# Rebalancing the low-part residual work between GpSimd and VectorE ahead of the expert blocks, and moving the first block's gather preparation later

A Trainium2 kernel in raw Bass, reviewed for correctness before it was run.

## The reference

~~~python
import jax, jax.numpy as jnp
from jax import lax
import numpy as np
D_MODEL = 1024
BATCH = 1
SEQ = 512
DEPTH = 2
CHUNK = 64
N_MEM = 256
SB_HEADS = 8
SB_HEAD_DIM = 64
SB_WIDTH = SB_HEADS * SB_HEAD_DIM
SB_BLOCK = 128
CV_WIDTH = D_MODEL // 2
CV_KERNEL = 31
SC_WIDTH = D_MODEL // 2
SC_KERNEL = 3
N_BRANCH = 3
OFF_SB = 0
OFF_CV = OFF_SB + 3 * SB_WIDTH
OFF_SC = OFF_CV + 2 * CV_WIDTH
OFF_GATE = OFF_SC + 3 * SC_WIDTH
IN_WIDTH = OFF_GATE + N_BRANCH * D_MODEL
XA_HEADS = 4
XA_HEAD_DIM = D_MODEL // XA_HEADS
PEER_HEADS = 8
N_KEYS = 128
N_EXPERTS = N_KEYS * N_KEYS
PEER_KEY_DIM = 128
PEER_TOPK = 16
PEER_BLOCK = 128
kernel_name = "hybrid_sb_conformer_shortconv_peer_block"
def rmsnorm(x, g, eps=1e-6):
    xf = x.astype(jnp.float32)
    y = xf * lax.rsqrt(jnp.mean(xf * xf, axis=-1, keepdims=True) + eps)
    return (y * g.astype(jnp.float32)).astype(x.dtype)
def layernorm(x, g, b, eps=1e-5):
    xf = x.astype(jnp.float32)
    mu = jnp.mean(xf, axis=-1, keepdims=True)
    var = jnp.mean(jnp.square(xf - mu), axis=-1, keepdims=True)
    y = (xf - mu) * lax.rsqrt(var + eps)
    return (y * g.astype(jnp.float32) + b.astype(jnp.float32)).astype(x.dtype)
def causal_depthwise_conv(x, w):
    k, c = w.shape
    return lax.conv_general_dilated(
        x, w[:, None, :], window_strides=(1,), padding=[(k - 1, 0)],
        dimension_numbers=("NWC", "WIO", "NWC"), feature_group_count=c)
def stick_breaking_attention(q, k, v):
    q = q.transpose(0, 2, 1, 3)
    k = k.transpose(0, 2, 1, 3)
    v = v.transpose(0, 2, 1, 3)
    seq = q.shape[2]
    scale = SB_HEAD_DIM ** -0.5
    outs = []
    for i in range(seq // SB_BLOCK):
        lo, hi = i * SB_BLOCK, (i + 1) * SB_BLOCK
        qb, kb, vb = q[:, :, lo:hi], k[:, :, :hi], v[:, :, :hi]
        z = jnp.einsum("bhqd,bhkd->bhqk", qb, kb).astype(jnp.float32) * scale
        t_pos = lo + jnp.arange(SB_BLOCK)
        s_pos = jnp.arange(hi)
        mask = s_pos[None, :] < t_pos[:, None]
        log_beta = jax.nn.log_sigmoid(z)
        log_keep = jnp.where(mask, log_beta - z, 0.0)
        after = lax.cumsum(log_keep, axis=3, reverse=True) - log_keep
        a = jnp.where(mask, jnp.exp(log_beta + after), 0.0)
        outs.append(jnp.einsum("bhqk,bhkd->bhqd", a.astype(vb.dtype), vb))
    o = jnp.concatenate(outs, axis=2)
    return o.transpose(0, 2, 1, 3)
def hybrid_mixer(xn, w_in, conv_dw_w, conv_dw_b, conv_ln_g, conv_ln_b, sc_w, w_branch, b_gate, w_out):
    bsz, seq, _ = xn.shape
    p = xn @ w_in
    qkv = p[..., OFF_SB:OFF_CV].reshape(bsz, seq, 3, SB_HEADS, SB_HEAD_DIM)
    y_sb = stick_breaking_attention(qkv[:, :, 0], qkv[:, :, 1], qkv[:, :, 2]).reshape(bsz, seq, SB_WIDTH)
    cv_val, cv_gate = jnp.split(p[..., OFF_CV:OFF_SC], 2, axis=-1)
    u = cv_val * jax.nn.sigmoid(cv_gate)
    u = causal_depthwise_conv(u, conv_dw_w) + conv_dw_b
    y_cv = jax.nn.silu(layernorm(u, conv_ln_g, conv_ln_b))
    g_b, g_c, x_in = jnp.split(p[..., OFF_SC:OFF_GATE], 3, axis=-1)
    y_sc = g_b * causal_depthwise_conv(g_c * x_in, sc_w)
    branches = jnp.stack([y_sb, y_cv, y_sc], axis=2)
    proj = jnp.einsum("bsnc,ncd->bsnd", branches, w_branch)
    gates = jax.nn.sigmoid((p[..., OFF_GATE:] + b_gate).reshape(bsz, seq, N_BRANCH, D_MODEL))
    merged = jnp.sum(gates * proj, axis=2)
    return merged @ w_out
def memory_cross_attention(hn, mem, g_mem, wq, wkv, wo):
    bsz, seq, _ = hn.shape
    n_mem = mem.shape[1]
    q = (hn @ wq).reshape(bsz, seq, XA_HEADS, XA_HEAD_DIM)
    kv = (rmsnorm(mem, g_mem) @ wkv).reshape(bsz, n_mem, 2, XA_HEADS, XA_HEAD_DIM)
    k, v = kv[:, :, 0], kv[:, :, 1]
    s = jnp.einsum("bshd,bmhd->bhsm", q, k).astype(jnp.float32) * (XA_HEAD_DIM ** -0.5)
    a = jax.nn.softmax(s, axis=-1).astype(v.dtype)
    o = jnp.einsum("bhsm,bmhd->bshd", a, v).reshape(bsz, seq, D_MODEL)
    return o @ wo
def peer_ffn(hn, wq, sub_keys, u, v):
    bsz, seq, d = hn.shape
    q = (hn @ wq).reshape(bsz, seq, PEER_HEADS, 2, PEER_KEY_DIM)
    sc = jnp.einsum("bshpc,hpnc->bshpn", q, sub_keys).astype(jnp.float32)
    v1, i1 = lax.top_k(sc[..., 0, :], PEER_TOPK)
    v2, i2 = lax.top_k(sc[..., 1, :], PEER_TOPK)
    cand = (v1[..., :, None] + v2[..., None, :]).reshape(bsz, seq, PEER_HEADS, PEER_TOPK * PEER_TOPK)
    top, ci = lax.top_k(cand, PEER_TOPK)
    e1 = jnp.take_along_axis(i1, ci // PEER_TOPK, axis=-1)
    e2 = jnp.take_along_axis(i2, ci % PEER_TOPK, axis=-1)
    idx = e1 * N_KEYS + e2
    g = jax.nn.softmax(top, axis=-1).astype(hn.dtype)
    n_tok = bsz * seq
    n_sel = PEER_HEADS * PEER_TOPK
    xt = hn.reshape(n_tok // PEER_BLOCK, PEER_BLOCK, d)
    it = idx.reshape(n_tok // PEER_BLOCK, PEER_BLOCK, n_sel)
    gt = g.reshape(n_tok // PEER_BLOCK, PEER_BLOCK, n_sel)
    def block(args):
        xb, ib, gb = args
        a = jnp.einsum("td,ted->te", xb, u[ib])
        w = gb * jax.nn.gelu(a, approximate=False)
        return jnp.einsum("te,ted->td", w, v[ib])
    return lax.map(block, (xt, it, gt)).reshape(bsz, seq, d)
def setup_inputs(seed: int = 0) -> dict:
    key = jax.random.key(seed)
    ks = jax.random.split(key, 24)
    f32 = jnp.float32
    nrm = lambda k, shape, s: jax.random.normal(k, shape, f32) * s
    gain = lambda k, shape: 1.0 + 0.01 * jax.random.normal(k, shape, f32)
    L, D = DEPTH, D_MODEL
    return {
        "x": jax.random.normal(ks[0], (BATCH, SEQ, D), f32),
        "mem": jax.random.normal(ks[1], (BATCH, N_MEM, D), f32),
        "norm_mix_g": gain(ks[2], (L, D)),
        "w_in": nrm(ks[3], (L, D, IN_WIDTH), D ** -0.5),
        "conv_dw_w": nrm(ks[4], (L, CV_KERNEL, CV_WIDTH), CV_KERNEL ** -0.5),
        "conv_dw_b": nrm(ks[5], (L, CV_WIDTH), 0.01),
        "conv_ln_g": gain(ks[6], (L, CV_WIDTH)),
        "conv_ln_b": nrm(ks[7], (L, CV_WIDTH), 0.01),
        "sc_w": nrm(ks[8], (L, SC_KERNEL, SC_WIDTH), SC_KERNEL ** -0.5),
        "w_branch": nrm(ks[9], (L, N_BRANCH, SB_WIDTH, D), SB_WIDTH ** -0.5),
        "b_gate": nrm(ks[10], (L, N_BRANCH * D), 0.01),
        "w_out": nrm(ks[11], (L, D, D), D ** -0.5),
        "norm_xa_g": gain(ks[12], (L, D)),
        "norm_mem_g": gain(ks[13], (L, D)),
        "xa_wq": nrm(ks[14], (L, D, D), D ** -0.5),
        "xa_wkv": nrm(ks[15], (L, D, 2 * D), D ** -0.5),
        "xa_wo": nrm(ks[16], (L, D, D), D ** -0.5),
        "norm_ffn_g": gain(ks[17], (L, D)),
        "peer_wq": nrm(ks[18], (L, D, PEER_HEADS * 2 * PEER_KEY_DIM), D ** -0.5),
        "peer_keys": nrm(ks[19], (L, PEER_HEADS, 2, N_KEYS, PEER_KEY_DIM), PEER_KEY_DIM ** -0.5),
        "peer_u": nrm(ks[20], (L, N_EXPERTS, D), D ** -0.5),
        "peer_v": nrm(ks[21], (L, N_EXPERTS, D), PEER_HEADS ** -0.5),
        "final_g": gain(ks[22], (D,)),
    }
def reference(x, mem, norm_mix_g, w_in, conv_dw_w, conv_dw_b, conv_ln_g, conv_ln_b, sc_w,
              w_branch, b_gate, w_out, norm_xa_g, norm_mem_g, xa_wq, xa_wkv, xa_wo,
              norm_ffn_g, peer_wq, peer_keys, peer_u, peer_v, final_g):
    h = x
    for l in range(DEPTH):
        h = h + hybrid_mixer(rmsnorm(h, norm_mix_g[l]), w_in[l], conv_dw_w[l], conv_dw_b[l],
                             conv_ln_g[l], conv_ln_b[l], sc_w[l], w_branch[l], b_gate[l], w_out[l])
        h = h + memory_cross_attention(rmsnorm(h, norm_xa_g[l]), mem, norm_mem_g[l],
                                       xa_wq[l], xa_wkv[l], xa_wo[l])
        h = h + peer_ffn(rmsnorm(h, norm_ffn_g[l]), peer_wq[l], peer_keys[l], peer_u[l], peer_v[l])
    return rmsnorm(h, final_g)
_drawn_inputs = setup_inputs
def setup_inputs(seed=0):
    import zlib
    import numpy as np
    out = dict(_drawn_inputs(seed))
    spreads = {}
    factors = {'conv_ln_g': 3.082,
     'conv_ln_b': 3.306,
     'b_gate': 3.616,
     'norm_xa_g': 5.547,
     'norm_mem_g': 4.755,
     'final_g': 31.926,
     'norm_ffn_g': 3.615}
    for name, (base, spread) in spreads.items():
        noise = np.random.default_rng([zlib.crc32(name.encode()), seed]).standard_normal(out[name].shape)
        drawn = base * np.exp(spread * noise) if base else spread * noise
        out[name] = __import__('jax').numpy.asarray(drawn.astype(out[name].dtype))
    for name, factor in factors.items():
        out[name] = (out[name] * factor).astype(out[name].dtype)
    return out
~~~

## The kernel before

This version passed the check below.

Parts that the change does not touch are left out, as marked.

~~~python
from contextlib import ExitStack
import concourse.bass as bass
from concourse import mybir
P = 128
T = 512
D = 1024
KC = D // P
LAYERS = 2
TB = T // P
N_MEM = 256
MB = N_MEM // P
SB_TILES = 4
SB_HEADS = 8
CV_TAPS = 31
SC_TAPS = 3
XA_HEADS = 4
XA_DH = D // XA_HEADS
PH = 8
LISTS = 2 * PH
NK = 128
TOPK = 16
SEL = PH * TOPK
NEG = -3.0e38
PAR, PAR_COLS = {}, 0
# ... lines 25 to 29 left out
GT = P
DT = T - GT
DB = DT // P
FRONT = 12 + 8 + 12
BACK = 8 + 16 + 8 + 8 + 16
GATES = 3 * KC
PAIRS = NK // 2
FIRST = FRONT // 4 + KC + BACK // 4
GROUPS = P // 16
HALVES = 2 * GROUPS
LEAD = 11
BLOCK = HALVES + 1
EARLY = PAIRS
HELD = 2
STORED = EARLY - HELD
assert LEAD % 2 and LEAD + DB * BLOCK + 2 == EARLY
SELS_OF = (1, 1, 2)
SEL_EARLY = sum(SELS_OF) * HALVES
GB = 4
QUAD = 8
STEPS = 16
SELS = (SEL - SEL_EARLY) // (PAIRS // STEPS)
assert SEL_EARLY % GB == 0 and SELS % GB == 0
USES = FIRST + 4 * PAIRS // 4
G1 = FRONT // 4 + KC
FR = FRONT // 4 - 1
ROUNDED = [FR + KC - 1 + 8 + USES - FIRST] * 3 + [FR + 8 + USES - FIRST]
STREAM = 4 * PAIRS
HROWS = 16
ROUNDS = 2 * KC
# ... lines 60 to 63 left out
ACT = mybir.ActivationFunctionType
ALU = mybir.AluOpType
AX = mybir.AxisListType
ZW = [T - P * sb for sb in range(TB)]
ZO = [0, 512, 1024, 896]
ZCOLS = sum(ZW)
CONSTS = ("ident", "ones", "negones", "tri", "iota", "negmask", "steps")
SEGS = ((0, 1, 16), (1, 2, 8), (3, 4, 4), (7, 8, 2), (15, 1, 1))
ROW_START = [16 * g + r * w for g, (_, n, w) in enumerate(SEGS) for r in range(n)]
CAND = sum(n * w for _, n, w in SEGS)
assert len(ROW_START) == TOPK and all((i + 1) * (w + 1) > TOPK for f, n, w in SEGS for i in range(f, f + n))
def build_trunk(nc, xT, memT, par_d, const_d, front_d, gates_d, branch_d, back_d, keys_d, expert_d, up_rows, down_rows, outT):
    gate_d = nc.dram_tensor("gate_table", (DB * GROUPS, P, NK, 16), F32, kind="Internal").ap()
    early_d = nc.dram_tensor("early_gelu", (2 * EARLY, P, DT), F32, kind="Internal").ap()
    ctx = ExitStack()
    with ctx:
        def sem(name):
            return ctx.enter_context(nc.semaphore(name))
# ... lines 82 to 88 left out
        SLOT = [0, 1024, 2048, 3072]
        RING = 3 * 1024 + 1536
        RAW = region(RING * 4)
        raw = place("raw", RAW, [RING], F32)
        WHI, WLO = region(RING * 4), region(RING * 4)
        whi = place("whi", WHI, [RING], F32R)
        wlo = place("wlo", WLO, [RING], F32R)
        TAIL = 4 * 1024 * 4
# ... lines 97 to 99 left out
        XHI, XLO = region(KC * T * 4), region(KC * T * 4)
        xhi = place("xhi", XHI, [KC, T], F32R)
        xlo = place("xlo", XLO, [KC, T], F32R)
        xtok = place("xtok", XHI, [KC, T], F32)[:, :, 0:GT]
        acc = place("acc", XLO, [KC, T], F32)[:, :, 0:GT]
        E = region(24 * T * 4)
        bhi = place("bhi", E, [12, T], F32R)
# ... lines 107 to 116 left out
        F = region(16 * T * 4)
# ... lines 118 to 130 left out
        S = E + 65536 + 4096
# ... lines 132 to 136 left out
        accd = place("accd", S, [DB, D], F32)
        ubuf = place("ubuf", E + 32768, [GB, KC, GT], F32)
        vbuf = place("vbuf", E + 49152, [GB, KC, GT], F32)
        keys = place("keys", E, [LISTS, NK], F32)
        gidx = place("gidx", E + 65536, [SEL], U32)
        gsel = place("gsel", E + 65536 + 512, [SEL], F32)
        weighted = place("weighted", E + 65536 + 1024, [2, DT], F32)
        early_even = (weighted[:, 0, :], weighted[:, 1, :])
# ... lines 145 to 160 left out
        SQ = region(4 * T * 4)
# ... lines 162 to 169 left out
        UP = region(SB_TILES * (T + 30) * 4 + (T + 2) * 4)
# ... lines 171 to 178 left out
        ps = ctx.enter_context(nc.psum_tensor("ps", [P, 8, T], F32))
# ... lines 180 to 192 left out
        OUT_BANK = (0, 1, 2, 4, 6, 3, 5, 0)
# ... lines 194 to 233 left out
        act_loaded = [sem(f"act_loaded{k}") for k in range(2)]
        xt_turned, xtok_hi, gidx_ready = sem("xt_turned"), sem("xtok_hi"), sem("gidx_ready")
        u_loaded = [sem(f"u_loaded{k}") for k in range(GB)]
        v_loaded = [sem(f"v_loaded{k}") for k in range(GB)]
# ... lines 238 to 241 left out
        NORMS = 4 * KC
        zps = ps[:, 4:7, :].rearrange("p a b -> p (a b)")
        @block.sync
        def _(sp_):
# ... lines 246 to 253 left out
            with eng.Fori(0, LAYERS) as L:
# ... lines 255 to 265 left out
                XB = (BACK - LISTS) // 4
# ... lines 267 to 271 left out
                lay = eng.snap(L * 1)
                eng.wait_ge(h_ready, (L + 1) * ROUNDS)
                eng.dma_start(keys[:, :, :], keys_d[lay]).then_inc(keys_loaded, 16)
                with eng.Fori(1, LISTS // 4) as i:
                    for s in range(4):
                        feed(s, L, i + (G1 + XB), L * BACK + i * 4 + (s + BACK - LISTS), back_d)
                def stream(n):
                    feed(n % 4, L, FIRST + n // 4, L * STREAM + n, expert_d)
                def store_early(i):
                    for m in range(2):
                        eng.wait_ge(early_ready[m], L * EARLY + (i + 1))
                        eng.dma_start(early_d[2 * (i + HELD) + m], early(i, m)).then_inc(early_stored[2 * (i % 2) + m], 16)
                def store_gates(y):
                    eng.wait_ge(g_copied, L * (DB * P // 4) + (4 * y + 4))
                    eng.dma_start(gate_d[y], gbuf[:, y % 2, :, :]).then_inc(g_stored[y % 2], 16)
                for n in range(4):
                    stream(n)
                for i in range(EARLY):
                    for m in range(2):
                        stream(2 * i + 4 + m)
                    b, k = divmod(i - LEAD - 3, BLOCK)
                    if i >= LEAD + 3 and k < HALVES and k % 2 == 0:
                        store_gates(b * GROUPS + k // 2)
                    if 1 <= i <= STORED:
                        store_early(i - 1)
                for s in range(4):
                    eng.wait_ge(early_stored[s], (L + 1) * (STORED // 2 * 16))
                eng.nop(nofuse=True)
                with eng.Fori(0, PAIRS // 2 - 1) as k:
                    for s in range(4):
                        feed(s, L, k + (FIRST + PAIRS // 2 + 1), L * STREAM + k * 4 + (2 * PAIRS + 4 + s), expert_d)
            eng.wait_ge(out_ready, KC)
            eng.dma_start(outT, h[:, :, :]).then_inc(out_stored, 16)
            eng.wait_ge(out_stored, 16)
        @block.gpsimd
        def _(pool):
            eng = nc.gpsimd
            def cut(s, L, use, width=1024):
                a, b = SLOT[s], SLOT[s] + width
                pool.wait_ge(loaded[s], (L * USES + use + 1) * 16)
                pool.wait_ge(used[s], L * USES + use)
                pool.nop(nofuse=True)
                eng.tensor_copy(whi[:, a:b], raw[:, a:b])
                pool.drain()
                eng.tensor_tensor(wlo[:, a:b], raw[:, a:b], whi[:, a:b].bitcast(F32), ALU.subtract).then_inc(split[s], 1)
            def low(s, L, count):
                a, b = SLOT[s], SLOT[s] + 1024
                pool.wait_ge(rounded[s], L * ROUNDED[s] + count)
                eng.tensor_tensor(wlo[:, a:b], raw[:, a:b], whi[:, a:b].bitcast(F32), ALU.subtract).then_inc(split[s], 1)
            def lows(L, n, done):
                with pool.Fori(0, n) as i:
                    for s in range(4):
                        low(s, L, i + (FR + (KC - 1 if s < 3 else 0) + done + 1))
            with pool.Fori(0, LAYERS) as L:
                def low_up(n):
                    low(n % 4, L, FR + (KC - 1 if n % 4 < 3 else 0) + 8 + n // 4 + 1)
                for s in range(4):
                    cut(s, L, L * 0)
                for s in range(3):
                    cut(s, L, FRONT // 4)
                cut(3, L, FRONT // 4, width=1536)
                with pool.Fori(1, KC) as i:
                    for s in range(3):
                        low(s, L, i + FR)
                    cut(3, L, i + FRONT // 4, width=1536)
                with pool.Fori(G1, G1 + 4) as i:
                    for s in range(4):
                        cut(s, L, i)
                lows(L, 5, 0)
                with pool.Fori(G1 + 9, G1 + 11) as i:
                    for s in range(4):
                        cut(s, L, i)
                lows(L, 6, 5)
                def up_row(e):
                    if e >= GB:
                        pool.wait_ge(dot_done, L * SEL + (e - GB + 1))
                    pool.nop(nofuse=True)
                    eng.indirect_dma_start(ubuf[:, e % GB, :, :].rearrange("p a b -> p (a b)"), None, up_rows,
                                           bass.IndirectOffsetOnAxis(ap=gidx[:, e:e + 1], axis=0)).then_inc(u_loaded[e % GB], 16)
                def down_row(e):
                    if e >= GB:
                        pool.wait_ge(axpy_done, L * SEL + (e - GB + 1))
                    pool.nop(nofuse=True)
                    eng.indirect_dma_start(vbuf[:, e % GB, :, :].rearrange("p a b -> p (a b)"), None, down_rows,
                                           bass.IndirectOffsetOnAxis(ap=gidx[:, e:e + 1], axis=0)).then_inc(v_loaded[e % GB], 16)
                pool.wait_ge(gidx_ready, L + 1)
                for e in range(GB):
                    up_row(e)
                for e in range(GB):
                    down_row(e)
                old = range(0)
                for count in [n for n in SELS_OF for _ in range(HALVES)] + [(SEL - SEL_EARLY) // PAIRS] * PAIRS + [0]:
                    new = range(old.stop, old.stop + count)
                    for e in new:
                        if e + GB < SEL:
                            up_row(e + GB)
                    for e in old:
                        if e + GB < SEL:
                            down_row(e + GB)
                    old = new
        @block.scalar
        def _(act):
            A = nc.scalar.activation
            eps6, eps5 = small[:, 0:1], small[:, 1:2]
            def panel(s, L, use):
                act.wait_ge(used[s], L * USES + use + 1)
            def round_panel(s, L, use):
                act.wait_ge(loaded[s], (L * USES + use + 1) * 16)
                A(whi[:, SLOT[s]:SLOT[s] + 1024], raw[:, SLOT[s]:SLOT[s] + 1024], ACT.Copy).then_inc(rounded[s], 1)
            def norm(L, k, src, w, hi, final=None, summed=False):
                for c in range(KC):
                    n = k * KC + c
                    if final is not None:
                        act.wait_ge(h_final, final + c + 1)
                    act.wait_ge(sq_used, L * NORMS + (n - 1 if n >= 2 else 0))
                    A(sq[:, c % 2, 0:w], src(c), ACT.Square).then_inc(sq_ready, 1)
                if summed:
                    act.wait_ge(sums_done, L * 2 + k)
                else:
                    act.wait_ge(sq_used, L * NORMS + (k + 1) * KC)
                A(std[:, 0:w], ps[:, 7, 0:w], ACT.Sqrt, scale=1.0 / D, bias=eps6).then_inc(std_ready, 1)
                for c in range(KC if hi is not None else 0):
                    norm_hi(L, k, w, hi, c)
            def norm_hi(L, k, w, hi, c):
                act.wait_ge(xf_ready, L * NORMS + k * KC + c + 1)
                A(hi[:, c, :], xf[:, c % 2, 0:w], ACT.Copy).then_inc(xhi_ready, 1)
            def load_gates(j, q, y0, y1):
                at = act.snap(j * (2 * STEPS) + QUAD * q)
                act.dma_start(gtile[q % 2][:, y0:y1, :, :], gate_d[y0:y1, :, bass.ds(at, QUAD), :].rearrange("h p a t -> p h a t")).then_inc(gt_loaded[q % 2], 16)
            def gates_stored(L, n):
                for s in range(2):
                    act.wait_ge(g_stored[s], (L * (DB * GROUPS // 2) + n) * 16)
                act.nop(nofuse=True)
            def load_acts(j, r):
                at = act.snap(j * (2 * STEPS) + 2 * r)
                act.dma_start(act_e[:, r % 2, :, :], early_d[bass.ds(at, 2)].rearrange("a p t -> p a t")).then_inc(act_loaded[r % 2], 16)
            act.wait_ge(consts_ready, 4)
            act.wait_ge(x_loaded, 16)
            with act.Fori(0, LAYERS) as L:
                act.wait_ge(par_loaded, (L + 1) * 16)
                norm(L, 0, lambda c: h[:, c, :], T, xhi, L * KC)
                for i in range(12):
                    panel(i % 4, L, i // 4)
                    A((qT, kT, vT)[i // 4][:, i % 4, :], ps[:, i % 4, :], ACT.Copy, scale=0.125 if i < 4 else 1.0).then_inc(qkv_copied, 1)
                    round_panel(i % 4, L, i // 4 + 1)
                for b in range(TB):
                    act.wait_ge(vt_done, L * TB + b + 1)
                    A(vtok[:, b, :], ps[:, 4 + b, :], ACT.Copy).then_inc(vt_copied, 1)
                def cv(ct):
                    n = 2 * ct + 1
                    panel(n % 4, L, 3 + n // 4)
                    act.wait_ge(cv_u, L * SB_TILES + max(0, ct - 1))
                    A(xf[:, ct % 2, :], ps[:, n % 4, :], ACT.Sigmoid).then_inc(cv_sig, 1)
                def next_panel(n):
                    panel(n % 4, L, 3 + n // 4)
                    round_panel(n % 4, L, 4 + n // 4)
                def sc_copy(ct):
                    n = 8 + 3 * ct + 1
                    panel(n % 4, L, 3 + n // 4)
                    act.wait_ge(sc_cx, L * SB_TILES + ct)
                    A(sc_c[:, :], ps[:, n % 4, :], ACT.Copy).then_inc(sc_copied, 1)
                def sc_hi(ct):
                    act.wait_ge(sc_y, L * SB_TILES + ct + 1)
                    A(bhi[:, 8 + ct, :], yt[:, ct % 2, :], ACT.Copy).then_inc(shi_ready, 1)
                for hd in range(SB_HEADS):
                    n = L * SB_HEADS + hd + 1
                    act.wait_ge(z_done, n)
                    A(soft[:, :], zps[:, 0:ZCOLS], ACT.Abs)
                    act.drain()
                    A(soft[:, :], soft[:, :], ACT.Exp, scale=-1.0)
                    act.drain()
# ... lines 443 to 580 left out
                def coef(e, j=0):
# ... lines 582 to 584 left out
                    at = act.snap(j * SELS + (L * 0 + e))
                    A(coef_col(e), gelu_col(e), ACT.Copy, scale=gsel[:, bass.ds(at, 1)]).then_inc(coef_ready, 1)
                for i in range(LEAD):
                    early_pair(i)
                    if i == 1:
                        act.wait_ge(xt_turned, L * 2 + 1)
                        A(xtok, ps[:, 0:2, :].rearrange("p a (b n) -> p (a b) n", n=GT), ACT.Copy).then_inc(xtok_hi, 1)
                    if i == 5 or i == LEAD - 2:
                        pick_weights(int(i > 5))
# ... lines 594 to 664 left out
        def _(dve):
            V = nc.vector
            TT, TS, STT = V.tensor_tensor, V.tensor_scalar, V.scalar_tensor_tensor
# ... lines 668 to 698 left out
            def sum_squares(L, k, w):
                for c in range(1, KC):
                    if c > 1:
                        drain()
                    dve.wait_ge(sq_ready, L * NORMS + k * KC + c + 1)
                    TT(std[:, 0:w], sq[:, 0, 0:w] if c == 1 else std[:, 0:w], sq[:, c % 2, 0:w], ALU.add).then_inc(sq_used, 2 if c == 1 else 1)
            V.memset(small[:, 0:1], 1e-6).then_inc(consts_ready, 1)
            V.memset(small[:, 1:2], 1e-5).then_inc(consts_ready, 1)
# ... lines 707 to 716 left out
            with dve.Fori(0, LAYERS) as L:
# ... lines 718 to 728 left out
                def taps(ct, lo, hi):
                    for k in range(lo, hi):
                        drain()
                        w = pc("cw", ct * CV_TAPS + k)
                        if k == 0:
                            ins = TS(conv[:, ct, :], upad[:, ct, 0:T], w, pc("cb", ct), ALU.mult, ALU.add)
                        else:
                            ins = STT(out=conv[:, ct, :], in0=upad[:, ct, k:k + T], scalar=w, in1=conv[:, ct, :], op0=ALU.mult, op1=ALU.add)
                    if hi == CV_TAPS:
                        ins.then_inc(conv_ready, 1)
                def sc(ct):
# ... lines 740 to 745 left out
                    for k in range(1, SC_TAPS):
                        drain()
                        STT(out=sc_o[:, :], in0=cpad[:, k:k + T], scalar=pc("scw", ct * SC_TAPS + k), in1=sc_o[:, :], op0=ALU.mult, op1=ALU.add)
                    drain()
                    TT(yt[:, ct % 2, :], ps[:, b0 % 4, :], sc_o[:, :], ALU.mult).then_inc(sc_y, 1)
# ... lines 751 to 753 left out
                for hd in range(SB_HEADS):
                    dve.wait_ge(ln_ready, L * SB_HEADS + hd + 1)
                    STT(out=sp[:, :], in0=zps[:, 0:ZCOLS], scalar=0.0, in1=soft[:, :], op0=ALU.max, op1=ALU.add).then_inc(sp_ready, 1)
                    front_low(12 + 2 * hd + 4)
                    if hd == 5:
# ... lines 759 to 778 left out
                for ct in range(SB_TILES):
                    STT(out=conv[:, ct, :], in0=ps[:, 6, :], scalar=-1.0 / (SB_TILES * P), in1=conv[:, ct, :],
                        op0=ALU.mult, op1=ALU.add).then_inc(dev_ready, 1)
                dve.wait_ge(ln_std, L + 1)
                V.reciprocal(std[:, :], std[:, :])
# ... lines 784 to 790 left out
                def merge(dt, order, last, bank=(3, 4, 5), first=False):
                    total = share(first, 0)
                    for n, b in enumerate(order):
# ... lines 794 to 799 left out
                        if n:
                            drain()
                            TT(total, total, share(first, b), ALU.add)
                    drain()
                    V.tensor_copy(mghi[:, dt, :], total)
# ... lines 805 to 810 left out
                def residual(use, part=range(KC)):
                    for i in part:
                        panel(i % 4, L, use + i // 4)
                        TT(h[:, i, :], h[:, i, :], ps[:, i % 4, :], ALU.add).then_inc(h_ready, 1)
                sum_squares(L, 1, N_MEM)
                residual(G1, range(0, 4))
# ... lines 817 to 843 left out
                def pick(t, k):
                    picks = picks2[t % 2]
                    drain()
                    two = slice(k // 4 * 2 * TOPK, (k // 4 * 2 + 2) * TOPK)
                    if k % 4 == 0:
                        v = vals[:, t, k // 4 * 4:k // 4 * 4 + 4, :].rearrange("p (h q) j -> p q h j", q=2)
                        for g, (first, n, w) in enumerate(SEGS):
                            TT(cand[:, k // 2:k // 2 + 2, 16 * g:16 * g + n * w].rearrange("p h (i j) -> p h i j", i=n),
                               v[:, 0, :, first:first + n].unsqueeze(3).to_broadcast([P, 2, n, w]),
                               v[:, 1, :, 0:w].unsqueeze(2).to_broadcast([P, 2, n, w]), ALU.add)
                        TT(dinds[:, :, :], inds[:, t, k:k + 4, 1:1 + TOPK], inds[:, t, k:k + 4, 0:TOPK], ALU.subtract)
                        drain()
                    if k % 4 < 2:
                        hd = k // 4 * 2 + k % 4
                        a, z = slice(hd * TOPK, hd * TOPK + 8), slice(hd * TOPK + 8, (hd + 1) * TOPK)
                        V.max(picks[:, a], cand[:, hd, :])
                        drain()
                        V.max_index(rank[:, 0, a], picks[:, a], cand[:, hd, :])
                        V.match_replace(cand[:, hd, :], picks[:, a], cand[:, hd, :], NEG)
                        drain()
                        V.max(picks[:, z], cand[:, hd, :])
                        drain()
                        V.max_index(rank[:, 0, z], picks[:, z], cand[:, hd, :])
                        return
                    l4 = lookup[:, :, :, :].rearrange("p q (h k) j -> p q h k j", h=2)
                    i4 = dinds[:, :, :].rearrange("p (h q) j -> p q h j", q=2)
                    def chosen(q):
                        TT(l4[:, q], l4[:, q], i4[:, q].unsqueeze(2).to_broadcast([P, 2, TOPK, TOPK]), ALU.mult)
                    if k % 4 == 2:
                        TT(rank[:, 1, two], rank[:, 0, two], four.to_broadcast([P, 2 * TOPK]), ALU.logical_shift_right)
                        drain()
                        TT(rank[:, 1, two], fifteen.to_broadcast([P, 2 * TOPK]), rank[:, 1, two], ALU.logical_shift_right)
                        drain()
                        TT(rank[:, 1, two], rank[:, 0, two], rank[:, 1, two], ALU.bitwise_and)
                        drain()
                        TT(lookup[:, :, :, :], rank[:, :, two].unsqueeze(3).to_broadcast([P, 2, 2 * TOPK, TOPK]),
                           cst("steps", 2 * TOPK).rearrange("p (q j) -> p q j", q=2).unsqueeze(2).to_broadcast([P, 2, 2 * TOPK, TOPK]), ALU.is_ge)
                        drain()
                        chosen(0)
                    else:
                        chosen(1)
                        drain()
                        V.tensor_reduce(eidx[:, 0:2, two], lookup[:, :, :, :], AX.X, ALU.add)
                def pick_gaps(t):
                    p3 = picks2[t % 2][:, :].rearrange("p (h k) -> p h k", k=TOPK)
                    V.tensor_copy(small[:, 40:48], p3[:, :, 0])
                    drain()
                    TT(p3, p3, small[:, 40:48].unsqueeze(2).to_broadcast([P, PH, TOPK]), ALU.subtract).then_inc(pick_diff, 1)
                def pick_shares(t, out):
                    p3 = picks2[t % 2][:, :].rearrange("p (h k) -> p h k", k=TOPK)
                    dve.wait_ge(pick_exp, L * TB + t + 1)
                    V.tensor_reduce(small[:, 48:56], p3, AX.X, ALU.add)
                    drain()
                    V.reciprocal(small[:, 40:48], small[:, 48:56])
                    drain()
                    return TT(out.rearrange("p (h k) -> p h k", k=TOPK), p3,
                              small[:, 40:48].unsqueeze(2).to_broadcast([P, PH, TOPK]), ALU.mult)
                V.memset(inds[:, :, :, 0:1], 0)
                drain()
                for l in range(LISTS):
                    hold(score_done, L * LISTS + l + 1)
                    scores = [ps[:, 4 + l % 4, tb * NK:(tb + 1) * NK] for tb in range(TB)]
                    for tb in range(TB):
                        V.max(vals[:, tb, l, 0:8], scores[tb])
                    drain()
                    for tb in range(TB):
                        V.match_replace(rest[:, tb, :], vals[:, tb, l, 0:8], scores[tb], NEG)
                    for tb in range(TB):
                        V.max_index(inds[:, tb, l, 1:9], vals[:, tb, l, 0:8], scores[tb]).then_inc(score_used, 1)
                    drain()
                    for tb in range(TB):
                        V.max(vals[:, tb, l, 8:16], rest[:, tb, :])
                    drain()
                    for tb in range(TB):
                        V.max_index(inds[:, tb, l, 9:17], vals[:, tb, l, 8:16], rest[:, tb, :])
                    drain()
                    if 4 <= l < 12:
                        pick(0, l - 4)
                def dot(e):
                    dve.wait_ge(u_loaded[e % GB], (L * (SEL // GB) + e // GB + 1) * 16)
                    V.tensor_tensor_reduce(out=ubuf[:, e % GB, :, :], in0=ubuf[:, e % GB, :, :], in1=xtok, scale=1.0, scalar=0.0,
                                           op0=ALU.mult, op1=ALU.add, accum_out=dot_col(e)).then_inc(dot_done, 1)
                def axpy(e):
                    dve.wait_ge(v_loaded[e % GB], (L * (SEL // GB) + e // GB + 1) * 16)
                    dve.wait_ge(coef_ready, L * SEL + e + 1)
                    STT(out=acc, in0=vbuf[:, e % GB, :, :], scalar=coef_col(e), in1=acc, op0=ALU.mult, op1=ALU.add).then_inc(axpy_done, 1)
                n, lead_low = 0, 12
                for t, k in [(0, k) for k in range(LISTS // 2, HALVES)] + [(1, k) for k in range(HALVES)]:
                    pick(t, k)
                    n += 1
                    if (t, k) == (0, HALVES - 1):
                        drain()
                        STT(out=eidx[:, 2, :], in0=eidx[:, 0, :], scalar=float(NK), in1=eidx[:, 1, :], op0=ALU.mult, op1=ALU.add)
                        pick_gaps(0)
                        drain()
                        TS(gidx[:, :], eidx[:, 2, :], base_col, None, ALU.add).then_inc(gidx_ready, 1)
                        drain()
                        TS(base_col, base_col, float(NK * NK), None, ALU.add)
                        dve.wait_ge(xtok_hi, L + 1)
                        dve.wait_ge(xt_turned, L * 2 + 2)
                        TT(xtok, xtok, ps[:, 2:4, :].rearrange("p a (b n) -> p (a b) n", n=GT), ALU.add)
                        V.memset(acc, 0.0)
                    if (t, k) == (1, HALVES - 1):
                        drain()
                        pick_gaps(1)
                    if n == 20:
                        pick_shares(0, gsel[:, :])
                    if n in (14, 17, 19, 21, 24):
                        low(lead_low)
                        low(lead_low + 1)
                        lead_low += 2
                pick_shares(1, eidx[:, 2, :]).then_inc(pick_ready, 1)
                def onehots(b, k):
                    at = 8 * k % HROWS
                    dve.wait_ge(rows_free, (L * DB + b) * P + (8 * k + 8))
                    for q, hot in ((1, onehot2), (0, onehot1)):
                        ins = TT(hot[:, at:at + 8, :], selT[:, q, 8 * k:8 * k + 8].unsqueeze(2).to_broadcast([P, 8, NK]),
                                 cst("iota").unsqueeze(1).to_broadcast([P, 8, NK]), ALU.is_equal)
                    ins.then_inc(hot_ready, 1)
                def axpys(sels):
                    for n, x in enumerate(sels):
                        if n:
                            drain()
                        axpy(x)
                e, old = 0, range(0)
                for b in range(DB):
                    i = LEAD + b * BLOCK
                    low(2 * i)
                    low(2 * i + 1)
                    hold(selT_ready, L * DB + b + 1)
                    for k in range(HALVES):
                        if k:
                            low(2 * (i + k))
                        onehots(b, k)
                        new = range(e, e + SELS_OF[b])
                        for x in new:
                            dot(x)
                        if k:
                            low(2 * (i + k) + 1)
                        axpys(old)
                        old, e = new, new.stop
                        if b + 1 < DB:
                            pick(b + 2, k)
                        else:
                            drain()
                    if b + 1 < DB:
                        drain()
                        pick_gaps(b + 2)
                    low(2 * (i + HALVES))
                    low(2 * (i + HALVES) + 1)
                    if b + 1 < DB:
                        pick_shares(b + 2, eidx[:, 2, :]).then_inc(pick_ready, 1)
                for n in range(2 * (LEAD + DB * BLOCK), 2 * EARLY):
                    low(n)
                def by_group(x):
                    return x.rearrange("p m (h t) -> p m h t", t=16)
                for r in range(PAIRS):
                    k, q = r % 2, r // 4 % 2
                    gates = gtile[q][:, :, 2 * (r % 4):2 * (r % 4) + 2, :].rearrange("p h m t -> p m h t")
                    drain()
                    dve.wait_ge(gt_loaded[q], (L * (PAIRS // 8) + r // 8 + 1) * (4 * 16))
                    if r == 0:
                        for m in range(2):
                            hold(early_ready[m], (L + 1) * EARLY - 1)
                        TT(by_group(weighted[:, :, :]), by_group(weighted[:, :, :]), gates, ALU.mult).then_inc(w_ready, 1)
                    elif r == 1:
                        for m in range(2):
                            dve.wait_ge(early_ready[m], (L + 1) * EARLY)
                            ins = TT(by_group(weighted[:, m:m + 1, :]), by_group(early_odd[m][:, :].unsqueeze(1)), gates[:, m:m + 1], ALU.mult)
                        ins.then_inc(w_ready, 1)
                    else:
                        dve.wait_ge(act_loaded[k], (L * (STORED // 2) + r // 2) * 16)
                        TT(by_group(weighted[:, :, :]), by_group(act_e[:, k, :, :]), gates, ALU.mult).then_inc(w_ready, 1)
                    new = range(e, SEL_EARLY + (SEL - SEL_EARLY) * (r + 1) // PAIRS)
                    for x in new:
                        dot(x)
                    low(2 * PAIRS + 2 * r)
                    dve.wait_ge(eh_ready, L * PAIRS + r + 1)
                    TT(el[:, k, :, :], weighted[:, :, :], eh[:, k, :, :].bitcast(F32), ALU.subtract).then_inc(el_ready, 1)
                    low(2 * PAIRS + 2 * r + 1)
                    axpys(old)
                    old, e = new, new.stop
                drain()
                axpys(old)
                for half in range(2):
                    if half:
                        panel(3, L, USES - 1)
                    else:
                        dve.wait_ge(down_done, L * (2 * DB - 1) + 3)
                    V.tensor_copy(accd[:, 2, half * T:(half + 1) * T], ps[:, acc_bank(2, half), :]).then_inc(acc_out2, 1)
                for c in range(KC):
                    dve.wait_ge(acc_turned, L * KC + c + 1)
                    TT(h[:, c, :], h[:, c, :], ps[:, OUT_BANK[c], :], ALU.add).then_inc(h_final, 1)
            dve.wait_ge(std_ready, LAYERS * 4 + 1)
            V.reciprocal(std[:, :], std[:, :])
            drain()
            for c in range(KC):
                STT(out=h[:, c, :], in0=h[:, c, :], scalar=pc("fin_g", c), in1=std[:, :], op0=ALU.mult, op1=ALU.mult).then_inc(out_ready, 1)
        @block.tensor
        def _(pe):
            MM, TR = nc.tensor.matmul, nc.tensor.transpose
            def linear(s, L, use, out, ahi, alo, chunks=range(KC), w0=0, done=None, part=None, each=None, t0=0):
                part = part or range(len(chunks))
                if part[0] == 0:
                    pe.wait_ge(split[s], L * USES + use + 1)
                for i in part:
                    c = chunks[i]
                    if each is not None:
                        pe.wait_ge(each[0], each[1] + (i + 1))
                    a = SLOT[s] + (w0 + i) * P
                    for n, (w, x) in enumerate(((whi, ahi), (whi, alo), (wlo, ahi))):
                        ins = MM(out, w[:, a:a + P], x[:, c, t0:], start=(i == 0 and n == 0), stop=(i == len(chunks) - 1 and n == 2))
                if part[-1] == len(chunks) - 1:
                    ins.then_inc(used[s] if done is None else done, 1)
            def two_linears(L, use, ahi, alo, ready):
# ... lines 1059 to 1080 left out
            with pe.Fori(0, LAYERS) as L:
# ... lines 1082 to 1280 left out
                def turn_gathered(n, x):
                    for c in range(KC):
                        ins = TR(ps[:, 2 * n + c // 4, (c % 4) * P:(c % 4 + 1) * P], x[:, c, 0:GT].bitcast(F32), cst("ident"))
                    ins.then_inc(xt_turned, 1)
                def early_pair(i, parity, use, bank=4):
                    for m in range(2):
                        pe.wait_ge(early_ready[m], L * EARLY + i)
                        linear(2 * parity + m, L, FIRST + use, ps[:, bank + m, 0:DT], xhi, xlo, t0=GT)
                def turn(t):
                    pe.wait_ge(pick_ready, L * DB + t)
# ... lines 1291 to 1347 left out
                for c in range(KC):
# ... lines 1349 to 1353 left out
                    for t in range(TB):
                        ins = TR(ps[:, OUT_BANK[c], t * P:(t + 1) * P], accd[:, t - 1, c * P:(c + 1) * P] if t else acc[:, c, :], cst("ident"))
                    ins.then_inc(acc_turned, 1)
            norm(LAYERS, 0, T)
def kernel(**inputs):
# ... lines 1359 to 1383 left out
    const = np.concatenate([
        np.eye(P, dtype=np.float32), np.ones((P, P), np.float32), -np.ones((P, P), np.float32),
        -low, np.tile(i, (P, 1)), low * np.float32(-1e30),
        np.tile(np.float32(ROW_START), (P, 1)), np.tile(i[:TOPK], (P, 1))], axis=1)
    L = LAYERS
# ... lines 1389 to 1406 left out
    for name, v in data.items():
        v = np.ascontiguousarray(v)
        arrays[f"in_{name}"] = v
        args.append(nc.dram_tensor(f"in_{name}", v.shape, mybir.dt.from_np(v.dtype), kind="ExternalInput").ap())
    out = nc.dram_tensor("out", (P, KC, T), F32, kind="ExternalOutput").ap()
# ... lines 1412 to 1415 left out
~~~

## The change

The change shortens the VectorE stretch between the top-k scoring and the first dense expert block. GpSimd, idle until the gather indices exist, takes the low parts of stream panels 12 and 13, so VectorE starts at panel 14 and needs four interleaved pairs instead of five. The softmax shares for the gathered tokens, the assembly of `xtok` and the clearing of `acc` move to the start of block 0. There they fill the time VectorE would spend waiting for `selT_ready`.

~~~diff
--- before.py
+++ after.py
@@ -353,8 +353,10 @@
                         pool.wait_ge(axpy_done, L * SEL + (e - GB + 1))
                     pool.nop(nofuse=True)
                     eng.indirect_dma_start(vbuf[:, e % GB, :, :].rearrange("p a b -> p (a b)"), None, down_rows,
                                            bass.IndirectOffsetOnAxis(ap=gidx[:, e:e + 1], axis=0)).then_inc(v_loaded[e % GB], 16)
+                low_up(12)
+                low_up(13)
                 pool.wait_ge(gidx_ready, L + 1)
                 for e in range(GB):
                     up_row(e)
                 for e in range(GB):
@@ -926,9 +928,9 @@
                 def axpy(e):
                     dve.wait_ge(v_loaded[e % GB], (L * (SEL // GB) + e // GB + 1) * 16)
                     dve.wait_ge(coef_ready, L * SEL + e + 1)
                     STT(out=acc, in0=vbuf[:, e % GB, :, :], scalar=coef_col(e), in1=acc, op0=ALU.mult, op1=ALU.add).then_inc(axpy_done, 1)
-                n, lead_low = 0, 12
+                n, lead_low = 0, 14
                 for t, k in [(0, k) for k in range(LISTS // 2, HALVES)] + [(1, k) for k in range(HALVES)]:
                     pick(t, k)
                     n += 1
                     if (t, k) == (0, HALVES - 1):
@@ -938,18 +940,12 @@
                         drain()
                         TS(gidx[:, :], eidx[:, 2, :], base_col, None, ALU.add).then_inc(gidx_ready, 1)
                         drain()
                         TS(base_col, base_col, float(NK * NK), None, ALU.add)
-                        dve.wait_ge(xtok_hi, L + 1)
-                        dve.wait_ge(xt_turned, L * 2 + 2)
-                        TT(xtok, xtok, ps[:, 2:4, :].rearrange("p a (b n) -> p (a b) n", n=GT), ALU.add)
-                        V.memset(acc, 0.0)
                     if (t, k) == (1, HALVES - 1):
                         drain()
                         pick_gaps(1)
-                    if n == 20:
-                        pick_shares(0, gsel[:, :])
-                    if n in (14, 17, 19, 21, 24):
+                    if n in (13, 16, 19, 22):
                         low(lead_low)
                         low(lead_low + 1)
                         lead_low += 2
                 pick_shares(1, eidx[:, 2, :]).then_inc(pick_ready, 1)
@@ -969,8 +965,14 @@
                 for b in range(DB):
                     i = LEAD + b * BLOCK
                     low(2 * i)
                     low(2 * i + 1)
+                    if b == 0:
+                        pick_shares(0, gsel[:, :])
+                        dve.wait_ge(xtok_hi, L + 1)
+                        dve.wait_ge(xt_turned, L * 2 + 2)
+                        TT(xtok, xtok, ps[:, 2:4, :].rearrange("p a (b n) -> p (a b) n", n=GT), ALU.add)
+                        V.memset(acc, 0.0)
                     hold(selT_ready, L * DB + b + 1)
                     for k in range(HALVES):
                         if k:
                             low(2 * (i + k))
~~~

## The check

The check is the build for the chip, then a run in the instruction-level simulator with its race detector on. The run must end, and the outputs must be finite and agree with the reference within bounds. The ways it can end:

A. it passes
B. a data race: two accesses to the same memory (SBUF, PSUM or DRAM) that nothing orders, a PSUM bank conflict among them
C. a semaphore race: a wait that different increments can meet, or an increment or clear that is not ordered with a wait and can change what the wait sees
D. deadlock or hang: instructions wait on each other for ever, whether the build finds the cycle, the simulator stops, or the run times out
E. NaN or inf turns up in an output or on the way
F. wrong values: finite, but they differ from the reference by more than the check allows
G. a read of memory that was never written or still holds another tile's data, or an access out of bounds
H. the build refuses the kernel: no space, an operand or instruction that the hardware rules do not allow, or a check of the builder such as low-precision accumulation
I. the chip stops the program with an error

## The review, before the run

**Panel counts.** GpSimd's two `lows` calls cover 5 + 6 = 11 uses per slot, of which 8 are back panels and 3 are stream rounds, so panels 0 to 11. `low_up(12)` waits for FR + 7 + 8 + 3 + 1, which is one past the last count of `lows(L, 6, 5)`. Panel 13 follows the same formula. VectorE takes 14 to 21 at `n in (13, 16, 19, 22)`, and block 0 starts with `low(22)`, since 2 * LEAD = 22. No panel is missed or done twice.

**`split[s]` with two incrementing engines.** VectorE's panel 16 reuses slot 0 after GpSimd's panel 12. Its rounding follows `used[0]`, which follows the PE's wait on `split[0]`. The earlier handoff from panel 8 to panel 12 had the same form. Safe.

**Deadlock.** Panels 12 and 13 appear to be rounded in ACT's `early_pair(4)`, which needs only GpSimd panels 8 and 9. GpSimd therefore passes them without `gidx_ready`. ACT's first `pick_weights` needs `pick_gaps(0)` at n = 8, before any VectorE low. Pairs 7, 8, 9 and 10 get their low parts at n = 13, 16, 19 and 22, each after its rounding can happen. `pick_weights(1)` follows pair 9, and `pick_gaps(1)` comes at n = 24. No cycle found.

**`gsel`, `picks2`, `small`.** `pick_shares(0, ...)` reads `picks2[0]` before `pick(2, 0)` can overwrite it. Both `small` ranges are protected by the drains inside `pick_shares`. ACT's reads of `gsel` should follow `dot_done`, and `dot(0)` is later in VectorE order. Safe.

**`acc`.** `V.memset(acc, 0.0)` still follows `xt_turned`. The first `axpy` runs at k = 1, after the drain that opens `pick(2, 0)`. Safe.

**PSUM banks 2 and 3.** The read `TT(xtok, xtok, ps[:, 2:4, :]...)` used to precede `pick_shares(1, ...).then_inc(pick_ready, 1)`; now it follows. If `turn(1)` or a lead pair writes bank 2 or 3, the old ordering is lost. The visible default for early pairs is bank 4. The gate products need `hot_ready`, which comes after the read. `turn`'s bank is not shown, so a small risk remains.

**`xtok`: least trusted.** In the old position, `TT(xtok, ...)` was followed by `pick(1, 0)`, whose first statement is `drain()`, and by many more drains before any dot. In the new position the VectorE order is:

- `TT(xtok, xtok, ps...)` writes `xtok`.
- `V.memset(acc, 0.0)`.
- `hold(selT_ready, ...)`.
- `onehots(0, 0)`: two `TT` instructions and no drain.
- `dot(0)`, because `SELS_OF[0]` is 1, reads `in1=xtok`.

At k = 0 the `if k:` lows are skipped, and `pick(b + 2, k)` with its drain comes only after the dot.

No semaphore closes the gap. `selT_ready` descends from `pick_ready`, raised before the `xtok` write. `u_loaded[0]` descends from `gidx_ready`, earlier still. `rows_free` for the first half comes from free rows.

The Trainium skill, page "VectorE: DVE Perf Modes", says that program order alone does not make a same-engine read-after-write safe. It also says an intervening operation removed the stale read on silicon, so the three between might hide it there. The kernel, however, drains such pairs regardless of distance. In the last block it uses `else: drain()` solely to separate `axpy` updates of `acc` that already have lows, one-hots and dots between them. A detector that demands this would report `xtok`.

The remaining question is `hold`, whose body is not shown. The explicit `drain()` ahead of the `early_ready` holds, and `nop(nofuse=True)` after waits on other engines, suggest a wait plus a nop. If it drains, the hazard closes.

**Numerics and shapes.** The arithmetic is unchanged; only position and engine differ.

Chances: A 37%, B 51%, C 3%, D 4%, E 1%, F 2%, G 1%, H 1%, I 0%.

Forecast: B

## The result

The version failed with a data race.

~~~text
RaceCondition: Single-core race (core 0)
READ(xtok_58) without proper synchronization with prior op WRITE(xtok_58) which is DVE instruction #938, but this READ is only synchronized with DVE instructions through #936.
Prior Instruction I-10166 : DVE TensorTensor wait:S[xt_turned]>=R[DVE_tmp_10163] out=[dt.float32@xtok_58_set:[[4096, 128], [512, 8], [1, 128]]] in=[dt.float32@xtok_58_set:[[4096, 128], [512, 8], [1, 128]], dt.float32@ps_set+1024:[[4096, 128], [1, 1024]]] op=AluOpType.add 
Current Instruction I-10184 : DVE TENSOR_TENSOR_REDUCE wait:S[u_loaded0]>=R[DVE_tmp_10181] out=[dt.float32@ubuf_91_set:[[4096, 128], [1, 1024]], dt.float32@small_122_set+8:[[64, 128], [1, 1]]] in=[dt.float32@ubuf_91_set:[[4096, 128], [1, 1024]], dt.float32@xtok_58_set:[[4096, 128], [512, 8], [1, 128]], 0, 1] isa_opcode=175 verify=True op_name=TENSOR_TENSOR_REDUCE rd1_en=True subdim=0 shape=CustomDveShape.STT imm2=0.0 row=1 perf_max=0 stateful=False 
~~~

## The repair

A later version passed the same check. Against the failing version:

~~~diff
--- before.py
+++ after.py
@@ -966,18 +966,19 @@
                     i = LEAD + b * BLOCK
                     low(2 * i)
                     low(2 * i + 1)
                     if b == 0:
                         pick_shares(0, gsel[:, :])
                         dve.wait_ge(xtok_hi, L + 1)
                         dve.wait_ge(xt_turned, L * 2 + 2)
                         TT(xtok, xtok, ps[:, 2:4, :].rearrange("p a (b n) -> p (a b) n", n=GT), ALU.add)
                         V.memset(acc, 0.0)
+                        drain()
                     hold(selT_ready, L * DB + b + 1)
                     for k in range(HALVES):
                         if k:
                             low(2 * (i + k))
                         onehots(b, k)
                         new = range(e, e + SELS_OF[b])
                         for x in new:
                             dot(x)
                         if k:
~~~

## Why

The fault lies in where `xtok` gets its final value. The change moved these lines from the pick loop to the start of block 0:

`TT(xtok, xtok, ps[:, 2:4, :].rearrange("p a (b n) -> p (a b) n", n=GT), ALU.add)`
`V.memset(acc, 0.0)`

In the earlier position they ran after pick (0, 15). The next pick was (1, 0), and `pick` opens with `drain()`. Every dot came long after that drain, so the `xtok` write was known to be complete. The safety of the write rested on a drain belonging to the code that followed it.

In the new position the VectorE order in block 0 is:

- `pick_shares(0, gsel[:, :])`: a `tensor_reduce`, a drain, a `reciprocal`, a drain, and a `TT` into `gsel`.
- Two semaphore waits, then the `TT` that writes `xtok`.
- The memset of `acc`.
- `hold(selT_ready, L * DB + b + 1)`.
- `onehots(b, k)` at k = 0, which is two `TT` instructions. The `if k:` lows are skipped.
- `dot(0)`, which reads `in1=xtok`. `SELS_OF[0]` is 1, so `new` is `range(0, 1)`.

No printed line drains between the write and the read. The next printed drain is at the head of `pick(b + 2, k)`, after `dot(0)`.

The tool's numbers fit this. The prior write is DVE instruction #938, and the read is synchronized only through #936. Apart from two semaphore waits, the `TT` into `gsel` stands directly before the `xtok` write, so if those waits are not counted it would be #937, and the last drain inside `pick_shares` stands just before that. The watermark of #936 therefore falls at that drain, whether or not drains are counted. This placing is inferred from code order, since the tool does not name #936.

The read waits on `u_loaded0`, which matches `dot(e)` with e % GB equal to 0. A later dot on that slot, such as e = 4, would come after a drain from `pick` and be synchronized past #938, so the read is `dot(0)`. The message also shows that `hold` did not raise the watermark past the write.

The waits ahead of the read did not supply the order. `u_loaded[0]` comes from a gather started after `gidx_ready`. The visible raise of `pick_ready` for block 0 stands before the `xtok` write. Neither reports that the write has finished.

The repair adds a single `drain()` after the memset and before `hold`. VectorE then finishes the `xtok` write before the one-hots and `dot(0)` start. This is a cure, because the order the code needed now exists on the engine that makes both accesses. The same drain also completes the `gsel` write and the `acc` memset. `acc` already had a drain before its first `axpy`, which runs at k = 1.

The other parts of the change are not involved. The passing version keeps `low_up(12)`, `low_up(13)`, `lead_low = 14`, the set `(13, 16, 19, 22)` and the moved position itself.

The report came from the first layer (`L` = 0), since the same write and read run there with no drain between them and the run stopped at the first race. The evidence does not show whether the `gsel` write would have been reported next, since the run stopped at the first race. A drain placed directly after the `xtok` write should also close the reported race (not run).

## On a chip

Probably little or no harm. The Trainium skill, page "VectorE: DVE Perf Modes", reports stale same-engine reads between consecutive instructions and says one intervening VectorE operation removed them, and here a memset and two one-hot operations lie between. That is a measurement on other instructions rather than a guarantee, and no chip run of this kernel is shown.

## The review in hindsight

The review named the fault and forecast the right letter. The deciding step was listing VectorE's instructions from the `xtok` write to `dot(0)` and noting that "`pick(b + 2, k)` with its drain comes only after the dot". It set this beside the old position, where `pick(1, 0)` opened with a drain. It also used the kernel's own habit, the `else: drain()` of the last block, to judge that three instructions in between would not satisfy the detector. The tool's message settled the point left open about `xtok`: `hold` did not order the write.

One loosely worded step remains. For `gsel` it said ACT's reads "should follow `dot_done`" and marked it safe. The `gsel` write sat in the same stretch without a drain before `dot(0)`, and the ground given was that `dot(0)`, which raises `dot_done`, is later in VectorE order. The run does not show that it was a fault.

## What to carry to other kernels

When a write is moved within one engine's program, find the drain or semaphore that used to stand between it and its first reader, and check that one still does. That drain may belong to the neighbouring code, as the one at the head of `pick` did here, and it does not travel with the moved lines. Check the first loop trip on its own, because guards such as `if k:` and empty ranges remove instructions there. Intervening operations on the same engine did not count as synchronization for the race detector.
